# A change to a kernel

A Trainium2 kernel in raw Bass. Each change is traced through the code before it is run; then its result is given, and at the end why.

## The inputs

From the reference program:

~~~python
D_MODEL = 1024
BATCH = 1
SEQ = 512
DEPTH = 2
N_MIXERS = 2
N_RET_LAYERS = (DEPTH + 1) // 2
N_CONV_LAYERS = DEPTH // 2
RET_HEADS = 4
RET_DK = 256
RET_DV = 512
RET_QK = RET_HEADS * RET_DK
RET_V = RET_HEADS * RET_DV
RET_IN = 2 * RET_QK + 2 * RET_V
RET_CHUNK = 128
ROPE_BASE = 10000.0
CONV_WIDTH = 31
MOE_GROUPS = 4
MOE_EXPERTS_PER_GROUP = 8
MOE_EXPERTS = MOE_GROUPS * MOE_EXPERTS_PER_GROUP
MOE_TOPK = 2
MOE_FF = 512
MOE_BLOCK = 128
NORM_EPS = 1e-6
kernel_name = "hybrid_retention_conformer_hmoe"
_drawn_inputs = setup_inputs
def setup_inputs(seed: int = 0) -> dict:
    key = jax.random.key(seed)
    ks = iter(jax.random.split(key, 32))
    D = D_MODEL
    f32 = jnp.float32
    def nrm(shape, scale):
        return jax.random.normal(next(ks), shape, f32) * scale
    x = jax.random.normal(next(ks), (BATCH, SEQ, D), f32)
    offs = jax.random.randint(next(ks), (BATCH, 1), 0, 1024, dtype=jnp.int32)
    positions = (jnp.arange(SEQ, dtype=jnp.int32)[None, :] + offs).astype(jnp.int32)
    return {
        "x": x,
        "positions": positions,
        "norm_mix_g": 1.0 + nrm((DEPTH, D), 0.01),
        "norm_ffn_g": 1.0 + nrm((DEPTH, D), 0.01),
        "ret_w_in": nrm((N_RET_LAYERS, D, RET_IN), D ** -0.5),
        "ret_head_g": 1.0 + nrm((N_RET_LAYERS, RET_V), 0.01),
        "ret_w_out": nrm((N_RET_LAYERS, RET_V, D), RET_V ** -0.5),
        "conv_w_pw1": nrm((N_CONV_LAYERS, D, 2 * D), D ** -0.5),
        "conv_b_pw1": nrm((N_CONV_LAYERS, 2 * D), 0.01),
        "conv_w_dw": nrm((N_CONV_LAYERS, CONV_WIDTH, D), CONV_WIDTH ** -0.5),
        "conv_b_dw": nrm((N_CONV_LAYERS, D), 0.01),
        "conv_ln_g": 1.0 + nrm((N_CONV_LAYERS, D), 0.01),
        "conv_ln_b": nrm((N_CONV_LAYERS, D), 0.01),
        "conv_w_pw2": nrm((N_CONV_LAYERS, D, D), D ** -0.5),
        "conv_b_pw2": nrm((N_CONV_LAYERS, D), 0.01),
        "moe_w_rg": nrm((DEPTH, D, MOE_GROUPS), D ** -0.5),
        "moe_b_rg": nrm((DEPTH, MOE_GROUPS), 0.01),
        "moe_w_re": nrm((DEPTH, D, MOE_EXPERTS), D ** -0.5),
        "moe_b_re": nrm((DEPTH, MOE_EXPERTS), 0.01),
        "moe_w_gate": nrm((DEPTH, MOE_EXPERTS, D, MOE_FF), D ** -0.5),
        "moe_w_up": nrm((DEPTH, MOE_EXPERTS, D, MOE_FF), D ** -0.5),
        "moe_w_down": nrm((DEPTH, MOE_EXPERTS, MOE_FF, D), MOE_FF ** -0.5),
        "final_norm_g": 1.0 + nrm((D,), 0.01),
    }
def setup_inputs(seed=0):
    import zlib
    import numpy as np
    out = dict(_drawn_inputs(seed))
    spreads = {}
    factors = {'ret_head_g': 12.794,
     'conv_b_pw1': 3.908,
     'conv_b_dw': 3.539,
     'conv_ln_g': 33.315,
     'conv_ln_b': 32.31,
     'conv_b_pw2': 21.432,
     'moe_b_rg': 15.118,
     'final_norm_g': 32.057,
     'norm_ffn_g': 5.572,
     'moe_b_re': 4.593}
    for name, (base, spread) in spreads.items():
        noise = np.random.default_rng([zlib.crc32(name.encode()), seed]).standard_normal(out[name].shape)
        drawn = base * np.exp(spread * noise) if base else spread * noise
        out[name] = jnp.asarray(drawn.astype(out[name].dtype))
    for name, factor in factors.items():
        out[name] = (out[name] * factor).astype(out[name].dtype)
    return out
~~~

## The kernel

This version passes the check below. Parts that the changes do not touch are left out, as marked.

~~~python
from contextlib import ExitStack
import numpy as np
import concourse.bass as bass
from concourse import mybir
ALU = mybir.AluOpType
ACT = mybir.ActivationFunctionType
F32 = mybir.dt.float32
F32R = mybir.dt.float32r
I32 = mybir.dt.int32
U32 = mybir.dt.uint32
AX = mybir.AxisListType.X
P = 128
S = 512
D = 1024
NT = S // P
KT = D // P
HEADS, DK, DV = 4, 256, 512
QK, RV = HEADS * DK, HEADS * DV
WIDTH = 31
PAD = WIDTH - 1
NG, NPG = 4, 8
NE = NG * NPG
FF = 512
NL = 2
EPS = 1e-6
BLK = 32
QW = D // 4
GRP = 8
NBLK = 72
BIG = 1.0e6
FAR = 1.0e30
SLOT = 4096
NSLOT = 6
NWT = 4
TILES = 8
C_ID, C_TRI, C_ONE, C_IOTA, C_MOD = 0, 128, 256, 384, 456
C_INV, C_QOFF, C_REV4, C_REV32, C_A = 584, 585, 586, 590, 622
C_EYE, NCONST = 630, 662
G_MIX, G_FFN, G_HEAD, B_PW1, B_DW, LN_G, LN_B, W_DW = 0, 16, 32, 48, 64, 72, 80, 88
NPAR = W_DW + KT * WIDTH
DEPTH = 3
LOOPED = NE // DEPTH * DEPTH
ROUNDS = 2
HELD = (15, 13)
DIAGS = 16
TWO_PI = 6.283185307179586
PI = 3.1415925
ROUND = 12582912.0
TURN = (6.28125, 0.0019350051879882812, 3.0199159819567e-07)
class Link:
    def __init__(self, eng, sem):
        self.eng, self.sem, self.n = eng, sem, 0
    def sent(self, ins):
        ins.then_inc(self.sem, 1)
        self.n = self.n + 1
    def wait(self):
        self.eng.wait_ge(self.sem, self.n)
    def done(self, ins):
        self.sent(ins)
        self.wait()
def program(nc, x_in, pos_in, const_in, decay_in, par_in, w_qk, w_v, w_g, w_out, w_pw1, w_pw2, b_pw2,
            w_router, b_router, w_gu0, w_gu1, w_down, g_final, out):
    with ExitStack() as ctx:
        def sb(name, shape, dt=F32):
            return ctx.enter_context(nc.sbuf_tensor(name, shape, dt))
        def sem(name):
            return ctx.enter_context(nc.semaphore(name))
        def sems(name, n):
            return [sem(f"{name}{i}") for i in range(n)]
        def next_tensor():
            return -(-nc.sbuf_base // 32) * 32
        ps = ctx.enter_context(nc.psum_tensor("ps", [P, 8, 512], F32))
# ... lines 73 to 84 left out
        trig = sb("trig", [P, 2, S])
        const = sb("const", [P, NCONST])
        par = sb("par", [P, NPAR])
        wr = sb("wr", [P, NL, KT, NG + NE])
# ... lines 89 to 104 left out
        def over(name, shape, under, words):
            return nc.alloc_sbuf_tensor_at(name, shape, F32R, offset=under + 4 * words)
# ... lines 107 to 115 left out
        block_hot_r = over("block_hot_r", [P, 8, NBLK], area_c_at, route_at)
        ident = const[:, C_ID:C_ID + P]
        ones = const[:, C_ONE:C_ONE + P]
        eps = small[:, 0:1]
        ss = small[:, 4:8]
# ... lines 121 to 164 left out
        y_dram = [nc.dram_tensor(f"y_dram{l}", [8 * S, QW], F32, kind="Internal").ap() for l in range(NL)]
# ... lines 166 to 175 left out
        dve_link = sem("dve_link")
# ... lines 177 to 183 left out
        hi_ready, lo_ready, tile_used = sem("hi_ready"), sem("lo_ready"), sem("tile_used")
        hThi_ready, hTlo_ready, oTlo_ready = sem("hThi_ready"), sem("hTlo_ready"), sem("oTlo_ready")
        combined = sem("combined")
        trig_arg = sem("trig_arg")
# ... lines 188 to 201 left out
        def both(name):
            return sems(name, NL)
# ... lines 204 to 215 left out
        def expert_base(l, s):
            experts = len(range(s // 3, NE, DEPTH))
            return after_ret[s] + l * (16 * experts + in_conv[s])
# ... lines 219 to 222 left out
        def diagonal(c, n):
            return diag[:, c, n, :] if n < DIAGS else diag_more[:, (n - DIAGS) * KT + c, :]
        def tile_column(output, k):
            return (k % 4) * D + (k // 4) * 512 if output else k * 512
# ... lines 227 to 229 left out
        def _(sp):
            def load_slot(s, w):
                sp.dma_start(places[s], w).then_inc(slot_loaded[s], 16)
            qk_all, v_all, g_all, o_all = (w.rearrange("h p c -> (h p) c") for w in (w_qk, w_v, w_g, w_out))
            sp.dma_start(const[:, :], const_in).then_inc(const_loaded, 16)
            for i in range(NT):
                sp.dma_start(x[:, i, :], x_in[i * P:(i + 1) * P, :]).then_inc(x_loaded[i], 16)
# ... lines 237 to 255 left out
            def first_experts(l, tiles):
                sources = [(w_gu0, 0), (w_gu1, 0), (w_down, 0), (w_gu0, 1), (w_gu1, 1), (w_down, 1)]
                for s, (w, e) in enumerate(sources):
                    if s < 4:
                        sp.wait_ge(lo_ready, tiles[s])
                    elif s == 4:
                        sp.wait_ge(tile_used, NWT + tiles[4])
                    load_slot(s, w[l, e])
            first_experts(0, [ret_tiles - n * TILES for n in (3, 2, 1, 0, 0)])
            for l in range(NL):
# ... lines 266 to 310 left out
                if l == 0:
# ... lines 312 to 318 left out
                    load_slot(2, w_down[1, 0])
                    sp.wait_ge(hTlo_ready, 3 * KT)
                    load_slot(6, w_gu0[1, 2])
                    load_slot(7, w_gu1[1, 2])
# ... lines 323 to 334 left out
        def _(pool):
            def split_lo(n, place, s, at):
                pool.wait_ge(hi_ready, n + 1)
                nc.gpsimd.tensor_tensor(w_lo[:, place, :], ring[:, s, at:at + 512],
                                        w_hi[:, place, :].bitcast(F32), ALU.subtract).then_inc(lo_ready, 1)
# ... lines 340 to 344 left out
            for l in range(NL):
                def scatter(b):
                    pool.indirect_dma_start(
                        y_dram[l], bass.IndirectOffsetOnAxis(ap=idx_s[:, b:b + 1].bitcast(U32), axis=0),
                        y_out[:, b, :], None, bounds_check=scatter_bound, oob_is_err=False) \
                        .then_inc((scattered_lo if b < GRP // 2 else scattered_hi)[l], 16)
# ... lines 351 to 364 left out
                with pool.Fori(0, steps) as g:
                    pool.tensor_copy(idx_s[:, :], idx[:, bass.ds(GRP * g, GRP)]).then_inc(idx_copied[l], 1)
                    pool.wait_ge(idx_copied[l], g + 1)
                    for b in range(GRP):
                        pool.wait_ge(y_ready[l], GRP * g + (b + 1))
                        pool.nop(nofuse=True)
                        scatter(b)
                        if b == GRP - 2:
# ... lines 373 to 378 left out
                for b in range(GRP):
                    pool.wait_ge(y_ready[l], GRP * steps + (b + 1))
                    pool.nop(nofuse=True)
                    scatter(b)
                pool.wait_ge(scattered_lo[l], 8 * GRP * steps + 8 * GRP)
# ... lines 384 to 387 left out
        def _(act):
            link = Link(act, act_link)
            def norm_roots(n, x_ready):
                for i in range(NT):
                    x_ready(i)
                    link.done(nc.scalar.activation(xn[:, i, :], x[:, i, :], ACT.Square, accum_out=ss[:, i:i + 1]))
                    nc.scalar.activation(rt[:, i:i + 1], ss[:, i:i + 1], ACT.Sqrt, bias=eps,
                                         scale=1.0 / D).then_inc(root_ready, 1)
            def split_hi(n, place, s, at):
                act.wait_ge(tile_used, n + 1)
                nc.scalar.copy(w_hi[:, place, :], ring[:, s, at:at + 512]).then_inc(hi_ready, 1)
            def norm_hi(n, m, gain):
                for k in range(KT):
                    act.wait_ge(hT_mm, KT * n + k + 1)
                    nc.scalar.activation(hT_hi[:, k, :], ps[:, k, :], ACT.Copy,
                                         scale=par[:, gain + k:gain + k + 1]).then_inc(hThi_ready, 1)
            def turned_x(n):
                for k in range(0, KT, 2):
                    act.wait_ge(hT_mm, KT * n + k + 1)
                    nc.scalar.copy(hT[:, k, :], ps[:, k, :]).then_inc(hT_even, 1)
            def expert_norm(l):
                act.wait_ge(rstd_ready[l], 1)
                for i in range(NT):
                    nc.scalar.activation(xn[:, i, :], x[:, i, :], ACT.Copy, scale=rstd[:, i:i + 1]) \
                        .then_inc(xn_ready, 1)
# ... lines 413 to 426 left out
                    act.wait_ge(y_free[l], t + 1)
                    nc.scalar.copy(area_c[:, bass.ds((t % GRP) * QW + 4096, QW)], ps[:, 4, 0:QW]) \
                        .then_inc(y_ready[l], 1)
                act.wait_ge(y_ready[l], total)
                act.sem_inc(y_ready[l], GRP)
            act.dma_start(par[:, :], par_in).then_inc(par_loaded, 16)
            act.wait_ge(par_loaded, 16)
            norm_hi(0, 0, G_MIX)
            for h in range(HEADS):
                A, B = banks_of[h % 2]
                def split(s, first, last):
                    for k in range(first, last):
                        split_hi(4 * TILES * h + (s * TILES + k), k % NWT, s, tile_column(s == 3, k))
                act.wait_ge(slot_loaded[0], 16 * h + 16)
                split(0, 0, NWT)
                if h == 0:
                    for i in range(NT):
                        act.wait_ge(x_loaded[i], 16)
                        link.sent(nc.scalar.activation(xn[:, i, :], x[:, i, :], ACT.Square,
                                                       accum_out=x_ss[:, i:i + 1]))
                    act.wait_ge(pad_zero, 1)
                    link.wait()
                    nc.scalar.activation(x_rt, x_ss, ACT.Sqrt, bias=eps, scale=1.0 / D).then_inc(x_root_ready, 1)
                split(0, NWT, TILES)
                if h == 0:
                    act.wait_ge(trig_arg, 2)
                    nc.scalar.activation(trig[:, :, :], trig[:, :, :], ACT.Sin).then_inc(trig_ready, 1)
                act.wait_ge(slot_loaded[1], 16 * h + 16)
                split(1, 0, TILES)
                act.wait_ge(slot_loaded[2], 16 * h + 16)
                split(2, 0, NWT)
                act.wait_ge(tile_used, 4 * TILES * h + (2 * TILES + NWT))
                if h == 0:
                    act.wait_ge(x_scale_ready, 1)
                for i in range(NT):
                    nc.scalar.activation(v[:, i, :], ps[:, B + i, :], ACT.Copy, scale=x_rstd2[:, i:i + 1]) \
                        .then_inc(v_ready, 1)
                split(2, NWT, TILES)
                act.wait_ge(slot_loaded[3], 16 * h + 16)
                split(3, 0, NWT)
                act.wait_ge(tile_used, 4 * TILES * h + (3 * TILES + NWT))
                for i in range(NT):
                    nc.scalar.activation(sg[:, i, :], ps[:, A + i, :], ACT.Silu, scale=x_rstd[:, i:i + 1]) \
                        .then_inc(sg_ready, 1)
                for i in range(NT):
                    act.wait_ge(pv_mm, 4 * h + (i + 1))
                    nc.scalar.activation(squares[:, i, :], ps[:, B + i, :], ACT.Square,
                                         accum_out=ss[:, i:i + 1]).then_inc(act_head, 1)
                    act.wait_ge(act_head, 4 * h + (i + 1))
                    nc.scalar.activation(rt[:, i:i + 1], ss[:, i:i + 1], ACT.Sqrt, bias=x_eps[:, i:i + 1],
                                         scale=1.0 / DV).then_inc(oroot_ready, 1)
                for f in range(NT):
                    act.wait_ge(tr_mm, 4 * h + (f + 1))
                    nc.scalar.activation(oT_hi[:, f, :], ps[:, A + f, :], ACT.Copy,
                                         scale=par[:, 4 * h + G_HEAD + f:4 * h + G_HEAD + f + 1]).then_inc(oT_ready, 1)
                split(3, NWT, TILES)
            turned_x(1)
            norm_roots(0, lambda i: act.wait_ge(x_added, 8 * HEADS + 8))
            expert_norm(0)
            expert_blocks(0)
            norm_roots(1, lambda i: act.wait_ge(combined, i + 1))
            norm_hi(2, 1, G_MIX + KT)
            def split_conv(first, last):
                for n in range(first, last):
                    if n % TILES == 0:
                        s = n // TILES % 4
                        act.wait_ge(slot_loaded[s], expert_base(1, s) - in_conv[s] + (16 if n < pw1_tiles else 32))
                    split_hi(ret_tiles + n, n % NWT, n // TILES % 4, tile_column(False, n % TILES))
            split_conv(0, TILES)
            for j in range(4):
                split_conv((j + 1) * TILES, (j + 1) * TILES + NWT)
                act.wait_ge(tile_used, ret_tiles + (j + 1) * TILES + NWT)
                for c in (2 * j, 2 * j + 1):
                    if c >= 2:
                        act.wait_ge(u_ready, c - 1)
                    nc.scalar.activation(sig[:, c % 2, :], ps[:, 4 * (j % 2) + 2 + c % 2, :], ACT.Sigmoid,
                                         bias=par[:, B_PW1 + KT + c:B_PW1 + KT + c + 1]).then_inc(sig_ready, 1)
                if j < 3:
                    split_conv((j + 1) * TILES + NWT, (j + 2) * TILES)
            for first, n in ((0, 4), (4, 2)):
                act.wait_ge(conv_mm, first // 4 + 1)
                for c in range(first, first + n):
                    nc.scalar.activation(z[:, c, :], ps[:, c, :], ACT.Identity,
                                         bias=par[:, B_DW + c:B_DW + c + 1]).then_inc(z_ready, 1)
            for c in range(KT):
                act.wait_ge(centred, c + 1)
                nc.scalar.activation(z_squares[:, c, :], z[:, c, :], ACT.Square).then_inc(squared, 1)
            act.wait_ge(var_mm, 1)
            nc.scalar.activation(ln_root, ps[:, 3, :], ACT.Sqrt, bias=eps, scale=1.0 / D).then_inc(lnroot_ready, 1)
            for k in range(KT):
                act.wait_ge(zn_ready, k + 1)
                nc.scalar.activation(z[:, k, :], z[:, k, :], ACT.Silu, bias=par[:, LN_B + k:LN_B + k + 1],
                                     scale=par[:, LN_G + k:LN_G + k + 1]).then_inc(zh_ready, 1)
                act.wait_ge(zh_ready, k + 1)
                nc.scalar.copy(hT_hi[:, k, :], z[:, k, :]).then_inc(hThi_ready, 1)
            split_conv(pw1_tiles + NWT, pw1_tiles + 2 * TILES)
            turned_x(3)
            norm_roots(2, lambda i: act.wait_ge(x2_added, NT + i + 1))
            expert_norm(1)
            expert_blocks(1)
            norm_roots(3, lambda i: act.wait_ge(combined, NT + i + 1))
        @block.tensor
        def _(pe):
            def turn_norm(n):
                for i in range(NT):
                    pe.wait_ge(xn_ready, 4 * (n - 1) + i + 1)
                    for k in range(KT):
                        last = nc.tensor.transpose(ps[:, k, i * P:(i + 1) * P], xn[:, i, k * P:(k + 1) * P], ident)
                        if i == NT - 1:
                            last.then_inc(hT_mm, 1)
            def turn_x(added, count):
                for k in range(KT):
                    for i in range(NT):
                        if k == 0:
                            pe.wait_ge(added, count - NT)
                        elif k == KT // 2:
                            pe.wait_ge(added, count - NT + i + 1)
                        last = nc.tensor.transpose(ps[:, k, i * P:(i + 1) * P], x[:, i, k * P:(k + 1) * P], ident)
                    last.then_inc(hT_mm, 1)
            def three(at, lhs, rhs, start, stop):
                nc.tensor.matmul(at, lhs[0], rhs[0], start=start, stop=False)
                nc.tensor.matmul(at, lhs[0], rhs[1], start=False, stop=False)
                return nc.tensor.matmul(at, lhs[1], rhs[0], start=False, stop=stop)
            def product(number, bank, weights_stand, operand=None, begin=True, last=True, tiles=range(TILES),
                        split=None, turned=None, done=None):
                tokens = operand or (hT_hi, hT_lo)
                for k in tiles:
                    w = (w_hi[:, k % NWT, :], w_lo[:, k % NWT, :])
                    pe.wait_ge(lo_ready, number(k) + 1)
                    if split is not None:
                        pe.wait_ge(hThi_ready, split[0] + k + 1)
                        pe.wait_ge(hTlo_ready, split[0] + max(k + 1, split[1]))
                    if turned is not None:
                        pe.wait_ge(oT_ready, turned + (k + 1))
                        pe.wait_ge(oTlo_ready, turned + (k + 1))
                    row = k % 4 if operand else k
                    for m in range(4):
                        cols = slice(m * P, (m + 1) * P)
                        start, stop = begin and k == tiles[0], last and k == tiles[-1]
                        if weights_stand:
                            ins = three(ps[:, bank + m, :], [t[:, cols] for t in w], [t[:, row, :] for t in tokens],
                                        start, stop)
                        else:
                            ins = three(ps[:, bank + m, :], [t[:, row, cols] for t in tokens], w, start, stop)
                        if done is not None and k == tiles[-1] and m < 3:
                            ins.then_inc(done, 1)
                    ins.then_inc(tile_used, 1)
            def pick_rows(l, t):
                pe.wait_ge(rows_known[l], t + 1)
                if not (isinstance(t, int) and t == 0):
                    pe.wait_ge(staged[l], t)
                for i in range(NT):
                    for g in range(4):
                        last = nc.tensor.matmul(ps[32 * g:32 * g + 32, 6, 0:QW], block_rows[:, i, :],
                                                xn[:, i, g * QW:(g + 1) * QW],
                                                start=(i == 0), stop=(i == NT - 1), tile_position=(0, 32 * g))
                last.then_inc(pick_mm[l], 1)
            def turn_block(l, t):
                pe.wait_ge(staged[l], t + 1)
                for c in range(2):
                    last = nc.tensor.transpose(ps[:, 1, c * P:(c + 1) * P], hg[:, c * P:(c + 1) * P], ident)
                last.then_inc(t1_mm[l], 1)
            def route(l):
                for k in range(KT):
                    pe.wait_ge(hT_odd if k % 2 else hT_even, 4 * l + k // 2 + 1)
                    last = nc.tensor.matmul(ps[0:NG + NE, 0, :], wr[:, l, k, :], hT[:, k, :],
                                            start=(k == 0), stop=(k == KT - 1))
                last.then_inc(logitT_mm[l], 1)
                pe.wait_ge(logitT_ready[l], 1)
                for i in range(NT):
                    last = nc.tensor.transpose(ps[:, 1, i * 64:i * 64 + NG + NE], logitsT[:, i * P:(i + 1) * P],
                                               ident[0:NG + NE, 0:NG + NE])
                last.then_inc(logit_mm[l], 1)
                pe.wait_ge(onehot_ready[l], 1)
                nc.tensor.matmul(ps[:, 5, 0:9 * NE], counting[:, 0, :], onehot_r[:, :], start=True, stop=False)
                for j in range(8):
                    last = nc.tensor.matmul(
                        ps[:, 5, (j + 1) * NE:9 * NE].rearrange("p (r e) -> p r e", e=NE), counting[:, 1, :],
                        onehot_r[:, j * NE:(j + 1) * NE].unsqueeze(1).to_broadcast([P, 8 - j, NE]),
                        start=False, stop=(j == 7))
                last.then_inc(rank_mm[l], 1)
                for i in range(NT):
                    pe.wait_ge(xn_ready, 4 * (2 * l) + i + 1)
                pick_rows(l, 0)
                turn_block(l, 0)
                pick_rows(l, 1)
                pe.wait_ge(spread_ready[l], 1)
                for j in range(8):
                    last = nc.tensor.matmul(ps[:, 7, 0:NBLK], slot_hot_r[:, j, :], block_hot_r[:, j, :],
                                            start=(j == 0), stop=(j == 7))
                last.then_inc(idx_mm[l], 1)
            def one_block(l, t, turn, s_gu0, s_gu1, s_down):
                gate_up = [places[s].rearrange("p (k w f) -> p k w f", k=KT // 2, w=2) for s in (s_gu0, s_gu1)]
                down = places[s_down].rearrange("p (k d) -> p k d", k=4)
                pe.wait_ge(hgT_ready[l], t + 1)
                for n, (s, done) in enumerate(((s_gu0, gu_half), (s_gu1, gu_mm))):
                    pe.wait_ge(slot_loaded[s], 16 * turn + (expert_base(l, s) + 16))
                    for k in range(KT // 2):
                        for g in range(4):
                            last = nc.tensor.matmul(ps[32 * g:32 * g + 32, 2, 0:256], hgT[:, n * (KT // 2) + k, :],
                                                    gate_up[n][:, k, :, g * P:(g + 1) * P],
                                                    start=(n == 0 and k == 0), stop=(n == 1 and k == KT // 2 - 1),
                                                    tile_position=(0, 32 * g))
                    last.then_inc(done[l], 1)
                pick_rows(l, t + 2)
                pe.wait_ge(act_ready[l], t + 1)
                nc.tensor.transpose(ps[:, 3, 0:P], a_e[:, :], ident).then_inc(t2_mm[l], 1)
                turn_block(l, t + 1)
                pe.wait_ge(aT_ready[l], t + 1)
                pe.wait_ge(slot_loaded[s_down], 16 * turn + (expert_base(l, s_down) + 16))
                for k in range(4):
                    for g in range(4):
                        last = nc.tensor.matmul(ps[32 * g:32 * g + 32, 4, 0:256], aT_e[:, k * BLK:(k + 1) * BLK],
                                                down[:, k, g * 256:(g + 1) * 256],
                                                start=(k == 0), stop=(k == 3), tile_position=(0, 32 * g))
                last.then_inc(y_mm[l], 1)
            def experts(l):
                with pe.Fori(0, LOOPED // DEPTH) as turn:
                    for n in range(DEPTH):
                        slots = slots_of[n]
                        first = pe.value_load(cum[0:1, bass.ds(DEPTH * turn + n, 1)], min_val=0, max_val=NBLK - 2)
                        after = pe.value_load(cum[0:1, bass.ds(DEPTH * turn + (n + 1), 1)], min_val=1, max_val=NBLK - 1)
                        with pe.Fori(first, after) as t:
                            one_block(l, t, turn, *slots)
                for e in range(LOOPED, NE):
                    first = pe.value_load(cum[0:1, e:e + 1], min_val=0, max_val=NBLK - 2)
                    after = pe.value_load(cum[0:1, e + 1:e + 2], min_val=1, max_val=NBLK - 1)
                    with pe.Fori(first, after) as t:
                        one_block(l, t, e // DEPTH, *slots_of[e % DEPTH])
            pe.sem_inc(tile_used, NWT)
            pe.wait_ge(const_loaded, 16)
            for i in range(NT):
                pe.wait_ge(x_loaded[i], 16)
                for k in range(KT):
                    last = nc.tensor.transpose(ps[:, k, i * P:(i + 1) * P], x[:, i, k * P:(k + 1) * P], ident)
                    if i == NT - 1:
                        last.then_inc(hT_mm, 1)
            with pe.Fori(0, HEADS // 2) as pair:
                for odd in range(2):
                    h, A, B = 2 * pair + odd, *banks_of[odd]
                    def tile(s):
                        return lambda k: 4 * TILES * h + (s * TILES + k)
                    pe.wait_ge(x_added, 8 * h + 4)
                    product(tile(0), A, True, split=(0, 4))
                    pe.wait_ge(x_added, 8 * h + 8)
                    product(tile(1), B, False)
                    pe.wait_ge(rot_ready, 4 * h + 4)
                    product(tile(2), A, False, last=False, tiles=range(TILES // 2))
                    for j in range(NT):
                        pe.wait_ge(v_ready, 4 * h + (j + 1))
                        for d in range(2):
                            last = nc.tensor.matmul(ps[:, B + j, 0:S - j * P], kT[:, d, j * P:(j + 1) * P],
                                                    qT[:, d, j * P:S], start=(d == 0), stop=(d == 1))
                        last.then_inc(sc_mm, 1)
                    product(tile(2), A, False, begin=False, tiles=range(TILES // 2, TILES))
                    pe.wait_ge(sT_ready, 4 * h + 4)
                    for i in range(NT):
                        for j in range(i + 1):
                            last = nc.tensor.matmul(ps[:, B + i, :], sT[:, j, i * P:(i + 1) * P], v[:, j, :],
                                                    start=(j == 0), stop=(j == i))
                        last.then_inc(pv_mm, 1)
                    for i in range(NT):
                        pe.wait_ge(on_ready, 4 * h + (i + 1))
                        if i == 0:
                            pe.wait_ge(sg_ready, 4 * h + 4)
                        for f in range(NT):
                            last = nc.tensor.transpose(ps[:, A + f, i * P:(i + 1) * P], sg[:, i, f * P:(f + 1) * P],
                                                       ident)
                            if i == NT - 1:
                                last.then_inc(tr_mm, 1)
                    for n, at in enumerate((B, A)):
                        if n:
                            pe.wait_ge(oTlo_ready, 4 * h + 4)
                        product(tile(3), at, False, operand=(oT_hi, oT_lo), tiles=range(4 * n, 4 * n + 4),
                                turned=(4 * h if n == 0 else None))
            turn_x(x_added, 8 * HEADS + 8)
            route(0)
            experts(0)
            turn_norm(2)
            for j in range(4):
                if j >= 2:
                    pe.wait_ge(u_ready, 2 * j - 2)
                product(lambda k: ret_tiles + j * TILES + k, 4 * (j % 2), True, split=(KT, 4))
            def square(r, c):
                return slice(32 * r, 32 * r + 32), slice(32 * c, 32 * c + 32)
            for m in range(ROUNDS):
                pe.wait_ge(u_ready, (6, 8)[m])
                for n in range(WIDTH - HELD[m]):
                    if n == 0 or n == DIAGS:
                        pe.wait_ge(diag_ready, KT if n == 0 else KT + 4)
                    for c in range(4):
                        for r in range(4):
                            rows, cols = square(r, c)
                            nc.tensor.matmul(ps[cols, 4 * m + r, :], diagonal(4 * m + c, n)[rows, :],
                                             uT[rows, 4 * m + c, HELD[m] + n:HELD[m] + n + S],
                                             start=(n == 0), stop=False, tile_position=(32 * r, 32 * c))
                pe.wait_ge(held_ready, 4 * m + 4)
                for c in range(4):
                    for r in range(4):
                        rows, cols = square(r, c)
                        last = nc.tensor.matmul(ps[cols, 4 * m + r, :], const[rows, C_EYE:C_EYE + BLK],
                                                held[m][rows, c, :], start=False, stop=True,
                                                tile_position=(32 * r, 32 * c))
                last.then_inc(conv_mm, 1)
            parts = ((z_sum, z_summed, 3), (z[:, 4, :], z_ready, 5), (z[:, 6, :], zv_ready, 1),
                     (z[:, 5, :], z_ready, 6), (z[:, 7, :], zv_ready, 2))
            for n, (part, ready, count) in enumerate(parts):
                pe.wait_ge(ready, count)
                last = nc.tensor.matmul(ps[:, 2, :], ones, part, start=(n == 0), stop=(n == len(parts) - 1))
            last.then_inc(mean_mm, 1)
            for c in range(KT):
                pe.wait_ge(squared, c + 1)
                last = nc.tensor.matmul(ps[:, 3, :], ones, z_squares[:, c, :], start=(c == 0), stop=(c == KT - 1))
            last.then_inc(var_mm, 1)
            pe.wait_ge(u_ready, KT)
            for n in range(2):
                product(lambda k: ret_tiles + pw1_tiles + n * TILES + k, 4 * n, False, split=(2 * KT, 0),
                        done=pw2_mm)
            turn_x(x2_added, 2 * NT)
            route(1)
            experts(1)
        @block.vector
        def _(dve):
            link = Link(dve, dve_link)
            V = nc.vector
            def scale_norm(n, tiles=range(NT)):
                for i in tiles:
                    dve.wait_ge(root_ready, 4 * (n - 1) + i + 1)
                    link.done(V.reciprocal(rstd[:, i:i + 1], rt[:, i:i + 1]))
                    if n < 4:
                        V.tensor_scalar(xn[:, i, :], x[:, i, :], rstd[:, i:i + 1], None, ALU.mult) \
                            .then_inc(xn_ready, 1)
                    else:
                        V.scalar_tensor_tensor(out=xn[:, i, :], in0=x[:, i, :], scalar=rstd[:, i:i + 1],
                                               in1=gfin[:, :], op0=ALU.mult, op1=ALU.mult).then_inc(xn_ready, 1)
            def turned_x(n):
                for k in range(1, KT, 2):
                    dve.wait_ge(hT_mm, KT * n + k + 1)
                    V.tensor_copy(hT[:, k, :], ps[:, k, :]).then_inc(hT_odd, 1)
            def expert_norm(l, n):
                dve.wait_ge(root_ready, 4 * (n - 1) + NT)
                V.reciprocal(rstd[:, :], rt[:, :]).then_inc(rstd_ready[l], 1)
            def norm_lo(n, m, gain):
                for k in range(KT):
                    dve.wait_ge(hThi_ready, KT * m + k + 1)
                    V.scalar_tensor_tensor(out=hT_lo[:, k, :], in0=ps[:, k, :], scalar=par[:, gain + k:gain + k + 1],
                                           in1=hT_hi[:, k, :].bitcast(F32), op0=ALU.mult, op1=ALU.subtract) \
                        .then_inc(hTlo_ready, 1)
            def first_max(l, scores, best, rev, n, oh, ready=None):
                shape = [P, NT, n]
                link.done(V.tensor_tensor(eq[:, :, 0:n], scores, best.unsqueeze(2).to_broadcast(shape), ALU.is_equal))
                link.done(V.tensor_tensor(eq[:, :, 0:n], eq[:, :, 0:n], rev.unsqueeze(1).to_broadcast(shape), ALU.mult))
                link.done(V.tensor_reduce(pick[:, :], eq[:, :, 0:n], AX, ALU.max))
                ins = V.tensor_tensor(oh, eq[:, :, 0:n], pick[:, :].unsqueeze(2).to_broadcast(shape), ALU.is_equal)
                if ready is None:
                    link.done(ins)
                else:
                    ins.then_inc(ready, 1)
            def know_rows(l, t):
                first = isinstance(t, int) and t == 0
                if not first:
                    dve.wait_ge(rows_known[l], t)
                    dve.wait_ge(pick_mm[l], t)
                dve.wait_ge(hot_step[l], 2 * t + 1)
                V.tensor_tensor(both_hot[:, :, :], const[:, C_MOD:C_MOD + BLK].unsqueeze(1).to_broadcast([P, 8, BLK]),
                                pos[:, :].unsqueeze(2).to_broadcast([P, 8, BLK]), ALU.is_equal) \
                    .then_inc(hot_step[l], 1)
                dve.wait_ge(hot_step[l], 2 * t + 2)
                V.tensor_tensor(block_rows[:, :, :], both_hot[:, 0:NT, :], both_hot[:, NT:2 * NT, :], ALU.add) \
                    .then_inc(rows_known[l], 1)
                V.tensor_scalar(pos[:, :], pos[:, :], -float(BLK), None, ALU.add).then_inc(hot_step[l], 1)
            def turned_block(l, t, gain):
                dve.wait_ge(t1_mm[l], t + 1)
                for c in range(2):
                    ins = V.tensor_tensor(
                        hgT[:, :, :].rearrange("p (q c) s -> p c q s", c=2)[:, c],
                        ps[:, 1, c * P:(c + 1) * P].rearrange("p (q s) -> p q s", q=4),
                        par[:, gain:gain + KT].rearrange("p (q c) -> p c q", c=2)[:, c].unsqueeze(2)
                        .to_broadcast([P, 4, BLK]), ALU.mult)
                ins.then_inc(hgT_ready[l], 1)
            def stage(l, t):
                if not (isinstance(t, int) and t == 0):
                    dve.wait_ge(t1_mm[l], t)
                dve.wait_ge(pick_mm[l], t + 1)
                V.tensor_copy(hg[:, :], ps[:, 6, 0:QW]).then_inc(staged[l], 1)
            def route(l, gain):
                dve.wait_ge(logitT_mm[l], 1)
                V.tensor_copy(logitsT, ps[0:NG + NE, 0, :]).then_inc(logitT_ready[l], 1)
                dve.wait_ge(logit_mm[l], 1)
                dve.wait_ge(rstd_ready[l], 1)
                for i in range(NT):
                    link.sent(V.scalar_tensor_tensor(out=logits[:, i, :], in0=ps[:, 1, i * 64:i * 64 + NG + NE],
                                                     scalar=rstd[:, i:i + 1], in1=bias_r[:, l, :],
                                                     op0=ALU.mult, op1=ALU.add))
                link.wait()
                lg = logits[:, :, 0:NG]
                link.done(V.tensor_reduce(best[:, :], lg, AX, ALU.max))
                V.tensor_tensor(group_exp.rearrange("p (i g) -> p i g", i=NT), lg,
                                best[:, :].unsqueeze(2).to_broadcast([P, NT, NG]), ALU.subtract) \
                    .then_inc(exp_arg[l], 1)
                first_max(l, lg, best[:, :], const[:, C_REV4:C_REV4 + NG], NG, group_hot[:, :, :])
                link.done(V.tensor_scalar(group_hot[:, :, :], group_hot[:, :, :], -1.0, FAR, ALU.add, ALU.mult))
                for i in range(NT):
                    link.sent(V.tensor_tensor(
                        le[:, i, :].rearrange("p (e g) -> p g e", g=NG),
                        logits[:, i, NG:NG + NE].rearrange("p (g e) -> p g e", g=NG),
                        group_hot[:, i, :].unsqueeze(2).to_broadcast([P, NG, NPG]), ALU.add))
                link.wait()
                rev = const[:, C_REV32:C_REV32 + NE]
                oh_r = onehot_r[:, 0:8 * NE].rearrange("p (j e) -> p j e", j=8)
                oh = oh_r.bitcast(F32)
                link.sent(V.tensor_scalar(onehot_r[:, 8 * NE:9 * NE], const[:, C_ONE:C_ONE + NE], 0.0, None, ALU.mult))
                link.done(V.tensor_reduce(best[:, :], le[:, :, :], AX, ALU.max))
                first_max(l, le[:, :, :], best[:, :], rev, NE, oh_r[:, 0:NT, :])
                link.done(V.scalar_tensor_tensor(out=le[:, :, :], in0=oh[:, 0:NT, :], scalar=-3.0 * FAR,
                                                 in1=le[:, :, :], op0=ALU.mult, op1=ALU.add))
                link.done(V.tensor_reduce(second[:, :], le[:, :, :], AX, ALU.max))
                V.tensor_tensor(expert_exp, second[:, :], best[:, :], ALU.subtract).then_inc(exp_arg[l], 1)
                first_max(l, le[:, :, :], second[:, :], rev, NE, oh_r[:, NT:2 * NT, :], onehot_ready[l])
                dve.wait_ge(rank_mm[l], 1)
                link.done(V.tensor_scalar(count[:, :], ps[:, 5, 8 * NE:9 * NE], BLK - 1.0, None, ALU.add))
                link.done(V.tensor_single_scalar(count[:, :], count[:, :], 5, ALU.arith_shift_right))
                link.done(V.tensor_scalar(blocks[:, :], count[:, :], 1.0, None, ALU.max))
                link.done(V.tensor_tensor_scan(upto[:, :], blocks[:, :], blocks[:, :], 0.0, ALU.add, ALU.bypass))
                link.sent(V.tensor_copy(cum[:, 1:NE + 1], upto[:, :]))
                link.done(V.tensor_scalar(count[:, 0:1], upto[:, NE - 1:NE], -1.0, None, ALU.add))
                V.tensor_single_scalar(cum[:, NE + 1:NE + 2], count[:, 0:1], 3, ALU.arith_shift_right) \
                    .then_inc(cum_ready[l], 1)
                link.done(V.tensor_tensor(upto[:, :], upto[:, :], blocks[:, :], ALU.subtract))
                rank3 = ps[:, 5, 0:8 * NE].rearrange("p (j e) -> p j e", j=8)
                link.done(V.tensor_tensor(work[:, :, :], rank3, oh, ALU.mult))
                link.done(V.tensor_reduce(rank[:, :], work[:, :, :], AX, ALU.add))
                link.done(V.tensor_tensor(work[:, :, :], oh, upto[:, :].unsqueeze(1).to_broadcast([P, 8, NE]), ALU.mult))
                link.done(V.tensor_reduce(base[:, :], work[:, :, :], AX, ALU.add))
                V.scalar_tensor_tensor(out=pos[:, :], in0=base[:, :], scalar=float(BLK), in1=rank[:, :],
# ... lines 862 to 868 left out
                link.sent(V.tensor_tensor(block_hot[:, :, :],
                                          const[:, C_IOTA:C_IOTA + NBLK].unsqueeze(1).to_broadcast([P, 8, NBLK]),
                                          base[:, :].unsqueeze(2).to_broadcast([P, 8, NBLK]), ALU.is_equal))
                stage(l, 0)
                know_rows(l, 1)
                turned_block(l, 0, gain)
                link.sent(V.tensor_tensor(slot_hot_r[:, :, :],
                                          const[:, C_MOD:C_MOD + P].unsqueeze(1).to_broadcast([P, 8, P]),
                                          rank[:, :].unsqueeze(2).to_broadcast([P, 8, P]), ALU.is_equal))
                link.wait()
                V.tensor_tensor(block_hot_r[:, :, :], block_hot[:, :, :],
                                const[:, C_A:C_A + 8].unsqueeze(2).to_broadcast([P, 8, NBLK]), ALU.mult) \
                    .then_inc(spread_ready[l], 1)
                stage(l, 1)
# ... lines 883 to 885 left out
                link.done(V.tensor_tensor(table, table, ps[:, 7, 0:NBLK], ALU.add))
                V.tensor_scalar(idx[:, :], table, 4.0, const[:, C_QOFF:C_QOFF + 1],
                                ALU.mult, ALU.add).then_inc(idx_ready[l], 1)
                dve.wait_ge(exp_ready[l], 2)
# ... lines 890 to 895 left out
            def expert_blocks(l, gain):
                total = dve.value_load(cum[0:1, NE:NE + 1], min_val=NE, max_val=NBLK - 1)
                with dve.Fori(0, total) as t:
                    dve.wait_ge(silu_ready[l], t + 1)
                    V.tensor_tensor(a_e[:, :], sg_e[:, :], ps[:, 2, P:2 * P], ALU.mult).then_inc(act_ready[l], 1)
                    dve.wait_ge(gu_mm[l], t + 1)
                    turned_block(l, t + 1, gain)
                    stage(l, t + 2)
                    know_rows(l, t + 3)
# ... lines 905 to 925 left out
            link.done(V.tensor_copy(ang, area_b[:, 0:S].bitcast(I32)))
            link.done(V.tensor_scalar(ang, ang, const[:, C_INV:C_INV + 1], None, ALU.mult))
            link.done(V.tensor_scalar(turns, ang, 1.0 / TWO_PI, ROUND, ALU.mult, ALU.add))
            link.done(V.tensor_scalar(turns, turns, ROUND, None, ALU.subtract))
# ... lines 930 to 940 left out
            for n, at in enumerate((C_TRI, C_ONE)):
                link.sent(V.tensor_copy(counting[:, n, :], const[:, at:at + P]))
            dve.wait_ge(router_loaded, 48)
            for l in range(NL):
# ... lines 945 to 998 left out
            for n, lot in ((0, range(KT)), (DIAGS, range(4, KT))):
                for c in lot:
                    at = W_DW + c * WIDTH + HELD[c // 4] + n
                    many = min(DIAGS, WIDTH - HELD[c // 4] - n)
                    dst = diag_more[:, c::KT, :][:, 0:many, :] if n else diag[:, c, 0:many, :]
                    V.tensor_tensor(dst, const[:, C_EYE:C_EYE + BLK].unsqueeze(1).to_broadcast([P, many, BLK]),
                                    par[:, at:at + many].unsqueeze(2).to_broadcast([P, many, BLK]),
                                    ALU.mult).then_inc(diag_ready, 1)
            link.wait()
            def glu(j):
                for c in (2 * j, 2 * j + 1):
                    dve.wait_ge(sig_ready, c + 1)
                    V.scalar_tensor_tensor(out=uT[:, c, PAD:PAD + S], in0=ps[:, 4 * (j % 2) + c % 2, :],
                                           scalar=par[:, B_PW1 + c:B_PW1 + c + 1], in1=sig[:, c % 2, :],
                                           op0=ALU.add, op1=ALU.mult).then_inc(u_ready, 1)
# ... lines 1014 to 1054 left out
            def scale_z(k):
                V.tensor_tensor(z[:, k, :], z[:, k, :], ln_scale, ALU.mult).then_inc(zn_ready, 1)
            scale_z(0)
            scale_z(1)
            for k in range(KT):
                dve.wait_ge(hThi_ready, 2 * KT + k + 1)
                V.tensor_tensor(hT_lo[:, k, :], z[:, k, :], hT_hi[:, k, :].bitcast(F32), ALU.subtract) \
                    .then_inc(hTlo_ready, 1)
                if k + 2 < KT:
                    scale_z(k + 2)
# ... lines 1065 to 1078 left out
_NAMES = ("x_in", "pos_in", "const_in", "decay_in", "par_in", "w_qk", "w_v", "w_g", "w_out", "w_pw1", "w_pw2", "b_pw2",
# ... lines 1080 to 1101 left out
def kernel(**inputs):
    import concourse.bacc as bacc
    from concourse.bass_utils import run_bass_kernel_spmd
    a = {k: np.asarray(v) for k, v in inputs.items()}
    const, decay = shape_constants()
    def columns(w):
        return w.reshape(-1, P).T
    def crossed(w):
        return w.reshape(2, 4, 4, BLK, -1).transpose(0, 2, 1, 3, 4).reshape(D, -1)
# ... lines 1111 to 1115 left out
    def slots(w):
        n = w.shape[1]
        return w.reshape(KT, P, n, 512).transpose(2, 1, 0, 3).reshape(n, P, SLOT)
    def tiled(w):
        rows, cols = w.shape[2:]
        return w.reshape(NL, NG, NPG, rows // P, P, cols).transpose(0, 2, 1, 4, 3, 5).reshape(NL, NE, P, SLOT)
# ... lines 1122 to 1124 left out
    arrays = {
        "x_in": a["x"][0], "pos_in": a["positions"], "const_in": const, "decay_in": decay, "par_in": par,
        "w_qk": slots(np.concatenate([w_in[:, 0:QK].reshape(D, HEADS, DK), w_in[:, QK:2 * QK].reshape(D, HEADS, DK)], 2)),
        "w_v": slots(w_in[:, 2 * QK:2 * QK + RV].reshape(D, HEADS, DV)),
# ... lines 1129 to 1138 left out
    aps = [nc.dram_tensor(n, arrays[n].shape, mybir.dt.from_np(arrays[n].dtype), kind="ExternalInput").ap()
           for n in _NAMES]
    out = nc.dram_tensor("out", (S, D), F32, kind="ExternalOutput").ap()
# ... lines 1142 to 1145 left out
~~~

## The check

Each version is built for the chip and then run in the instruction-level simulator with its race detector on. The run must end, and the outputs must be finite and agree with the reference within bounds. A version can fail by a data race, a semaphore race, a deadlock, NaN or inf, wrong values, a read of memory that it has not written, or a refusal by the build. The simulator fills memory that was never written with NaN and refuses most reads of bytes that still belong to an earlier tile.

## Change 1, to the kernel above

~~~diff
--- before.py
+++ after.py
@@ -543,6 +543,9 @@
                             pe.wait_ge(added, count - NT + i + 1)
                         last = nc.tensor.transpose(ps[:, k, i * P:(i + 1) * P], x[:, i, k * P:(k + 1) * P], ident)
                     last.then_inc(hT_mm, 1)
+            def stay_awake(bank, times):
+                for _ in range(times):
+                    nc.tensor.matmul(ps[:, bank, :], ident, const[:, 0:512], start=True, stop=True)
             def three(at, lhs, rhs, start, stop):
                 nc.tensor.matmul(at, lhs[0], rhs[0], start=start, stop=False)
                 nc.tensor.matmul(at, lhs[0], rhs[1], start=False, stop=False)
@@ -597,6 +600,7 @@
                     last = nc.tensor.transpose(ps[:, 1, i * 64:i * 64 + NG + NE], logitsT[:, i * P:(i + 1) * P],
                                                ident[0:NG + NE, 0:NG + NE])
                 last.then_inc(logit_mm[l], 1)
+                stay_awake(4, 6)
                 pe.wait_ge(onehot_ready[l], 1)
                 nc.tensor.matmul(ps[:, 5, 0:9 * NE], counting[:, 0, :], onehot_r[:, :], start=True, stop=False)
                 for j in range(8):
@@ -605,6 +609,7 @@
                         onehot_r[:, j * NE:(j + 1) * NE].unsqueeze(1).to_broadcast([P, 8 - j, NE]),
                         start=False, stop=(j == 7))
                 last.then_inc(rank_mm[l], 1)
+                stay_awake(4, 4)
                 for i in range(NT):
                     pe.wait_ge(xn_ready, 4 * (2 * l) + i + 1)
                 pick_rows(l, 0)
@@ -661,6 +666,9 @@
                     last = nc.tensor.transpose(ps[:, k, i * P:(i + 1) * P], x[:, i, k * P:(k + 1) * P], ident)
                     if i == NT - 1:
                         last.then_inc(hT_mm, 1)
+            pe.wait_ge(hThi_ready, 1)
+            pe.wait_ge(hTlo_ready, 1)
+            stay_awake(0, 4)
             with pe.Fori(0, HEADS // 2) as pair:
                 for odd in range(2):
                     h, A, B = 2 * pair + odd, *banks_of[odd]
@@ -703,6 +711,9 @@
             route(0)
             experts(0)
             turn_norm(2)
+            pe.wait_ge(hThi_ready, KT + 1)
+            pe.wait_ge(hTlo_ready, KT + 1)
+            stay_awake(0, 2)
             for j in range(4):
                 if j >= 2:
                     pe.wait_ge(u_ready, 2 * j - 2)
@@ -739,6 +750,7 @@
                 last = nc.tensor.matmul(ps[:, 3, :], ones, z_squares[:, c, :], start=(c == 0), stop=(c == KT - 1))
             last.then_inc(var_mm, 1)
             pe.wait_ge(u_ready, KT)
+            stay_awake(4, 5)
             for n in range(2):
                 product(lambda k: ret_tiles + pw1_tiles + n * TILES + k, 4 * n, False, split=(2 * KT, 0),
                         done=pw2_mm)
~~~

### Trace

1. The diff, hunk by hunk.
 - New helper `stay_awake(bank, times)`: F32 matmuls of `ident` against `const[:, 0:512]` into the whole of one PSUM bank, with no increment.
 - `route(l)`, after `logit_mm`: six into bank 4.
 - `route(l)`, after `rank_mm`: four into bank 4.
 - After the opening transposes: waits `hThi_ready` 1 and `hTlo_ready` 1, then four into bank 0.
 - After `turn_norm(2)`: waits for KT + 1 = 9 on both, then two into bank 0.
 - Before the second pointwise product: five into bank 4.

2. Operands. `ident = const[:, C_ID:C_ID + P]` is [128,128], and the moving operand has 512 of NCONST = 662 columns. The output is 512 fp32 = 2 KiB, exactly one bank, as the Trainium skill's PSUM page demands. Both operands are F32 in SBUF. `sp.dma_start(const[:, :], const_in)` fills them, and PE runs `pe.wait_ge(const_loaded, 16)` before its first transpose, ahead of every call. No printed line writes `const` again.

3. Can these matmuls break an open accumulation group? Each has `start=True, stop=True`, clearing the bits of its own bank only. In `route` the open-ended work is in banks 0, 1, 5, 6 and 7, and the rank group in bank 5 lies entirely between the two calls. Bank 4 next holds `y`, whose four column tiles start with `start=(k == 0)`. The products at banks 0 and 4 likewise begin with `start`. Nothing inherits the junk.

4. First call in `route`: who may still read bank 4? `turn_x` wrote it with k = 4, and ACT copies it with `nc.scalar.copy(hT[:, k, :], ps[:, k, :])`. The router loop at k = 4 waits `hT_even` for 4l + 3: 3 at l = 0 and 7 at l = 1. ACT increments once per even k, so k = 4 is the third of each four. Bank 4 is read out before the logits exist. DVE's odd k never touch it.

5. Second call in `route`: the printed DVE code then reads bank 5 (counts, ranks), bank 6 (`stage`), bank 1 (`turned_block`) and bank 7 (table). ACT's bank 4 read, `ps[:, 4, 0:QW]`, belongs to the blocks, whose `y_mm` comes from a later PE matmul; matmuls complete in program order by the skill's TensorE page. Parts of route and expert_blocks are left out, and no printed line puts another bank 4 access here.

6. Opening call on bank 0: do the waits cover both readers? ACT reads it at k = 0 in `norm_hi` and increments `hThi_ready` to 1. DVE's `norm_lo` at k = 0 waits that value, reads `ps[:, 0, :]`, then makes `hTlo_ready` 1. Both reads have ended.
 Could PE now hang? The transposes already sent `hT_mm` for all eight banks, and ACT needs only `par_loaded` besides. The old first product waited `hTlo_ready` for max(1, 4) = 4 anyway, and `pe.sem_inc(tile_used, NWT)` precedes the new waits. The new waits are weaker than one already on the path.

7. Call after `turn_norm(2)`: `hT_mm` counts 8 opening, 8 from `turn_x`, then 17 to 24 here. `norm_hi(2, 1, ...)` waits 16 + k + 1, and raises `hThi_ready` from 8 to 9 at k = 0. `norm_lo` with m = 1 needs that 9 and gives `hTlo_ready` 9. The first product waits KT + 4 = 12, so this wait is again weaker. Its readers of bank 0 are closed out.

8. Last call on bank 4: the convolution result there is read by ACT at c = 4, the fifth `z_ready`. Could the matmuls overtake it? The mean parts contain `(z[:, 4, :], z_ready, 5)` and later a wait for 6, both earlier on PE. Mean and variance occupy banks 2 and 3. The DVE handling of channels 6 and 7 is not all printed, but those results lie in banks 6 and 7. The older GLU reads of bank 4 closed at `u_ready` 8, before round two.

9. Semaphores: the printed increments of `hThi_ready` come from ACT alone and of `hTlo_ready` from DVE alone, each in ascending order. No increment was added, so the loop counts of `tile_used`, `pick_mm` and the rest are unchanged.

10. No fault was found on the printed lines. The riskiest access is the bank 4 write before the second pointwise product, closed by the `z_ready` 5 wait in `parts`. What remains is an unseen bank 4 access in the omitted route code. The forecast is a pass.

Verdict before the run: it passes the check (chance of passing: 90 in 100).

### Result

The version passed the check. It also gave the right result on a Trainium2 chip.

## Why change 1 passed

A near version failed with a data race:

~~~text
RaceCondition: Single-core race (core 0)
WRITE(x) without proper synchronization with prior op READ(x) which is PE instruction #4929, but this WRITE is only synchronized with PE instructions through #4927.
Prior Instruction I-3733 :  PE Matmult out=[dt.float32@ps_set:[[4096, 128], [1, 512]]] in=[dt.float32@x_set:[[4096, 128], [1, 512]], dt.float32@const_set:[[662, 128], [1, 128]]] start_tensor_calc=True stop_tensor_calc=True tile_size=(128, 128) tile_position=(0, 0) 
[cut]
~~~

From that version to this one:

~~~diff
--- before.py
+++ after.py
@@ -546,5 +546,5 @@
             def stay_awake(bank, times):
                 for _ in range(times):
-                    nc.tensor.matmul(ps[:, bank, :], ident, x[:, 0, 0:512], start=True, stop=True)
+                    nc.tensor.matmul(ps[:, bank, :], ident, const[:, 0:512], start=True, stop=True)
             def three(at, lhs, rhs, start, stop):
                 nc.tensor.matmul(at, lhs[0], rhs[0], start=start, stop=False)
~~~

Each filler matmul needs two protections: a free output bank and operands that no unordered write can reach.

For the bank, the riskiest spot is `stay_awake(4, 5)` before the second pointwise product. ACT's read of bank 4 at c = 4 is closed by the wait of 5 on `z_ready` in `parts`, earlier in PE's stream. Bank 0 is closed by `hThi_ready` and `hTlo_ready` at 1 and 9. In `route`, the `hT_even` wait at k = 4 closes ACT's read.

For the operands, `ident` and `const[:, 0:512]` lie in `const`, loaded once behind `const_loaded` and rewritten by no printed line. The fillers carry no increment, so a later writer of their operand must be ordered by some other PE increment; `const` has no later writer on the printed lines.

The near version read `x[:, 0, 0:512]` instead. `x` is rewritten as the layers add to it. The message names a PE matmul reading `x` and `const` as #4929, while the write was synchronized with PE only through #4927. That matmul is a filler by its operands. Which call and which write of `x` raced is not printed. The deciding rule, that a read which no waited PE increment covers leaves a later write unordered, comes from the message and the code.

The trace in hindsight. The forecast was right. Step 2 decided it, with "No printed line writes `const` again"; steps 4, 6, 7 and 8 closed the banks.

Step 6 holds in "The new waits are weaker than one already on the path": the old wait of 4 on `hTlo_ready` already implies 4 on `hThi_ready`, because `norm_lo` waits for `hThi_ready` at each k. Step 7 holds in the same way: 12 on `hTlo_ready` implies the 9 on both.

Steps 5 and 8 left unprinted route and DVE lines open; the pass settles those doubts for the simulator, and the chip run gave the right result.

To carry over. When filler matmuls without an increment are added, check that their output bank holds no open accumulation group and its readers have finished, and that their operands are either never rewritten or rewritten only behind a wait for an increment that a later PE matmul, transpose or drain carries.
